# Dense expert gates built by accumulating scatters into a zeroed DRAM table, with SBUF retention and dense-phase tiling resized to match

A Trainium2 kernel in Tile, reviewed for correctness before it was run.

## The reference

~~~python
import math
import jax, jax.numpy as jnp
from jax import lax
import numpy as np
D_MODEL = 1024
BATCH = 1
SEQ = 512
DEPTH = 1
N_HEADS = 16
N_KV_HEADS = 2
GROUP = N_HEADS // N_KV_HEADS
HEAD_DIM = 64
WINDOW = 128
BLOCK = 128
ATTN_SCALE = 1.0 / math.sqrt(HEAD_DIM)
NEG_INF = -1e30
POOL_WINDOWS = (2, 4, 8, 16)
N_POOL_GROUPS = len(POOL_WINDOWS)
POOL_GROUP = 128
POOL_W = N_POOL_GROUPS * POOL_GROUP
Q_W = N_HEADS * HEAD_DIM
KV_W = N_KV_HEADS * HEAD_DIM
IN_W = Q_W + 2 * KV_W + POOL_W + 2 * D_MODEL
SPLITS = (Q_W, Q_W + KV_W, Q_W + 2 * KV_W, Q_W + 2 * KV_W + POOL_W, Q_W + 2 * KV_W + POOL_W + D_MODEL)
PEER_HEADS = 8
N_KEYS = 128
N_EXPERTS = N_KEYS * N_KEYS
D_KEY = 256
D_HALF = D_KEY // 2
PEER_TOPK = 16
PEER_CHUNK = 128
EPS = 1e-5
kernel_name = 'hybrid_swa_pool_peer_block'
def rmsnorm(x, g):
    xf = x.astype(jnp.float32)
    y = xf * lax.rsqrt(jnp.mean(xf * xf, axis=-1, keepdims=True) + EPS)
    return (y * g.astype(jnp.float32)).astype(x.dtype)
def sliding_window_attention(q, k, v, sinks):
    b, s = q.shape[0], q.shape[1]
    nblk = s // BLOCK
    kp = jnp.pad(k, ((0, 0), (BLOCK, 0), (0, 0), (0, 0)))
    vp = jnp.pad(v, ((0, 0), (BLOCK, 0), (0, 0), (0, 0)))
    qb = q.reshape(b, nblk, BLOCK, N_KV_HEADS, GROUP, HEAD_DIM).swapaxes(0, 1)
    sink = sinks.astype(jnp.float32).reshape(1, N_KV_HEADS, GROUP, 1, 1)
    def one_block(args):
        i, qi = args
        start = i * BLOCK
        kb = lax.dynamic_slice_in_dim(kp, start, 2 * BLOCK, axis=1)
        vb = lax.dynamic_slice_in_dim(vp, start, 2 * BLOCK, axis=1)
        sc = jnp.einsum('bqhgd,bkhd->bhgqk', qi, kb).astype(jnp.float32) * ATTN_SCALE
        qpos = start + jnp.arange(BLOCK)
        kpos = start - BLOCK + jnp.arange(2 * BLOCK)
        rel = qpos[:, None] - kpos[None, :]
        mask = (rel >= 0) & (rel < WINDOW) & (kpos[None, :] >= 0)
        sc = jnp.where(mask, sc, NEG_INF)
        sc = jnp.concatenate([sc, jnp.broadcast_to(sink, sc.shape[:-1] + (1,))], axis=-1)
        p = jax.nn.softmax(sc, axis=-1)[..., :-1]
        return jnp.einsum('bhgqk,bkhd->bqhgd', p.astype(vb.dtype), vb)
    o = lax.map(one_block, (jnp.arange(nblk), qb))
    return o.swapaxes(0, 1).reshape(b, s, Q_W)
def multiscale_pool(p, w_grp, scale):
    b, s = p.shape[0], p.shape[1]
    pf = p.astype(jnp.float32).reshape(b, s, N_POOL_GROUPS, POOL_GROUP)
    c = jnp.cumsum(pf, axis=1)
    t1 = jnp.arange(1, s + 1, dtype=jnp.float32)
    outs = []
    for j, w in enumerate(POOL_WINDOWS):
        cj = c[:, :, j]
        lag = jnp.pad(cj, ((0, 0), (w, 0), (0, 0)))[:, :s]
        cnt = jnp.minimum(t1, float(w))[None, :, None]
        outs.append((cj - lag) / cnt - pf[:, :, j])
    pooled = jnp.stack(outs, axis=2).astype(p.dtype)
    y = jnp.einsum('bsgc,gcd->bsgd', pooled, w_grp).reshape(b, s, POOL_W)
    return y * scale
def peer(xn, w_query, sub_keys, u_tab, v_tab):
    b, s, d = xn.shape
    xt = xn.reshape((b * s) // PEER_CHUNK, PEER_CHUNK, d)
    def chunk(xc):
        c = xc.shape[0]
        q = (xc @ w_query).reshape(c, PEER_HEADS, 2, D_HALF)
        sc = jnp.einsum('chpd,hpkd->chpk', q, sub_keys).astype(jnp.float32)
        sv, si = lax.top_k(sc, PEER_TOPK)
        cand = (sv[:, :, 0, :, None] + sv[:, :, 1, None, :]).reshape(c, PEER_HEADS, PEER_TOPK * PEER_TOPK)
        cidx = (si[:, :, 0, :, None] * N_KEYS + si[:, :, 1, None, :]).reshape(c, PEER_HEADS, PEER_TOPK * PEER_TOPK)
        fv, fi = lax.top_k(cand, PEER_TOPK)
        idx = jnp.take_along_axis(cidx, fi, axis=-1)
        g = jax.nn.softmax(fv, axis=-1)
        u = u_tab[idx]
        a = jax.nn.gelu(jnp.einsum('chkd,cd->chk', u, xc).astype(jnp.float32), approximate=False)
        vv = v_tab[idx]
        return jnp.einsum('chk,chkd->cd', (g * a).astype(vv.dtype), vv)
    return lax.map(chunk, xt).reshape(b, s, d)
def setup_inputs(seed: int = 0) -> dict:
    key = jax.random.key(seed)
    ks = jax.random.split(key, 16)
    f32 = jnp.float32
    L = DEPTH
    nrm = lambda k, shape, std: jax.random.normal(k, shape, f32) * std
    return {
        'x': jax.random.normal(ks[0], (BATCH, SEQ, D_MODEL), f32),
        'ln_mix_g': 1.0 + nrm(ks[1], (L, D_MODEL), 0.05),
        'w_in': nrm(ks[2], (L, D_MODEL, IN_W), D_MODEL ** -0.5),
        'b_in': nrm(ks[3], (L, IN_W), 0.02),
        'attn_sinks': nrm(ks[4], (L, N_HEADS), 0.5),
        'w_attn_up': nrm(ks[5], (L, Q_W, D_MODEL), Q_W ** -0.5),
        'w_pool_grp': nrm(ks[6], (L, N_POOL_GROUPS, POOL_GROUP, POOL_GROUP), POOL_GROUP ** -0.5),
        'pool_scale': 1.0 + nrm(ks[7], (L, POOL_W), 0.1),
        'w_pool_up': nrm(ks[8], (L, POOL_W, D_MODEL), POOL_W ** -0.5),
        'w_o': nrm(ks[9], (L, D_MODEL, D_MODEL), D_MODEL ** -0.5),
        'ln_ffn_g': 1.0 + nrm(ks[10], (L, D_MODEL), 0.05),
        'w_query': nrm(ks[11], (L, D_MODEL, PEER_HEADS * D_KEY), D_MODEL ** -0.5),
        'sub_keys': nrm(ks[12], (L, PEER_HEADS, 2, N_KEYS, D_HALF), D_HALF ** -0.5),
        'u_experts': nrm(ks[13], (L, N_EXPERTS, D_MODEL), D_MODEL ** -0.5),
        'v_experts': nrm(ks[14], (L, N_EXPERTS, D_MODEL), PEER_HEADS ** -0.5),
        'ln_final_g': 1.0 + nrm(ks[15], (D_MODEL,), 0.05),
    }
def reference(x, ln_mix_g, w_in, b_in, attn_sinks, w_attn_up, w_pool_grp, pool_scale, w_pool_up, w_o,
              ln_ffn_g, w_query, sub_keys, u_experts, v_experts, ln_final_g):
    b, s, _ = x.shape
    h = x
    for l in range(DEPTH):
        xn = rmsnorm(h, ln_mix_g[l])
        z = xn @ w_in[l] + b_in[l]
        q, k, v, pz, ga, gp = jnp.split(z, SPLITS, axis=-1)
        q = q.reshape(b, s, N_KV_HEADS, GROUP, HEAD_DIM)
        k = k.reshape(b, s, N_KV_HEADS, HEAD_DIM)
        v = v.reshape(b, s, N_KV_HEADS, HEAD_DIM)
        y_a = sliding_window_attention(q, k, v, attn_sinks[l]) @ w_attn_up[l]
        y_p = multiscale_pool(pz, w_pool_grp[l], pool_scale[l]) @ w_pool_up[l]
        merged = jax.nn.sigmoid(ga) * y_a + jax.nn.sigmoid(gp) * y_p
        h = h + merged @ w_o[l]
        h = h + peer(rmsnorm(h, ln_ffn_g[l]), w_query[l], sub_keys[l], u_experts[l], v_experts[l])
    return rmsnorm(h, ln_final_g)
_drawn_inputs = setup_inputs
def setup_inputs(seed=0):
    import zlib
    import numpy as np
    out = dict(_drawn_inputs(seed))
    spreads = {}
    factors = {'b_in': 2.749, 'attn_sinks': 8.0}
    for name, (base, spread) in spreads.items():
        noise = np.random.default_rng([zlib.crc32(name.encode()), seed]).standard_normal(out[name].shape)
        drawn = base * np.exp(spread * noise) if base else spread * noise
        out[name] = __import__('jax').numpy.asarray(drawn.astype(out[name].dtype))
    for name, factor in factors.items():
        out[name] = (out[name] * factor).astype(out[name].dtype)
    return out
~~~

## The kernel before

This version passed the check below.

Parts that the change does not touch are left out, as marked.

~~~python
from contextlib import ExitStack
import numpy as np
import concourse.bass as bass
import concourse.bacc as bacc
import concourse.tile as tile
from concourse import mybir
from concourse.bass_utils import run_bass_kernel_spmd
from concourse.masks import make_identity
F32 = mybir.dt.float32
F32R = mybir.dt.float32r
I32 = mybir.dt.int32
U32 = mybir.dt.uint32
AF = mybir.ActivationFunctionType
ALU = mybir.AluOpType
AX = mybir.AxisListType
P = 128
D = 1024
KD = D // P
SEQ = 512
NBLK = SEQ // P
TQ = 256
HEADS = 16
NEG = -1e30
WINDOWS = (2, 4, 8, 16)
PH = 8
TOPK = 16
NKEY = 128
SEGS = ((0, 1, 16, 0), (1, 1, 8, 16), (2, 1, 5, 24), (3, 1, 4, 29), (4, 1, 3, 33), (5, 3, 2, 36), (8, 8, 1, 42))
NCAND = 50
FEW = ((0, 1, 8, 0, 0), (1, 1, 4, 16, 8), (2, 1, 2, 24, 12), (3, 1, 2, 29, 14), (4, 1, 1, 33, 16), (5, 1, 1, 36, 17),
       (6, 1, 1, 38, 18), (7, 1, 1, 40, 19))
NFEW = 20
EPS = 1e-5
LOW = -3e38
GB = 0
LB = 1
VB = 2
NV = 2
TU = SEQ - P
NT = TU // P
TD = NV * P
TG = 16
NG = TD // TG
AJ = 4
NI = 8
R_A = 3.8
LAG = 8
T_Z, T_A, T_O, T_W, T_S = 7.0, 0.5, 2.0, 1.2, 0.0
BEHIND = 3
HP = 400
U_S = 4
LOOK = 2
KEEP = 4
HELD = (42, 50)
SC = 1.4
RAW, ROWS, WB = 3, 5, 3
class Layer:
    def __init__(self, ctx, tc, a):
        self.ctx, self.tc, self.nc, self.a = ctx, tc, tc.nc, a
        nc = self.nc
        self.c = self.pool("const", 1)
        self.s = self.pool("small", 2)
        self.w = self.pool("wstream", 2)
        self.rows = self.pool("rows", ROWS, side="right", reuse_waits="tile")
        self.work, self.owed = [], 0.0
        self.xs = ExitStack()
        self.x = self.xs.enter_context(tc.tile_pool(name="xpair", bufs=1, side="right"))
        c = self.c
        self.ident = c.tile([P, P], F32, name="ident")
        make_identity(nc, self.ident)
        self.eps = c.tile([P, 1], F32, name="eps")
        nc.vector.memset(self.eps, EPS)
        nc.scalar.activation(self.s.tile([P, 1], F32, name="sd"), self.eps, AF.Sqrt)
        self.hg = c.tile([P, D], F32, name="hg")
        self.natg = c.tile([P, D], F32, name="natg")
        self.svg = c.tile([P, 16, TOPK], F32, name="svg")
        self.sig = c.tile([P, 16, TOPK], U32, name="sig")
        self.eig = c.tile([P, P], I32, name="eig")
        self.gwg = c.tile([P, P], F32, name="gwg")
        self.hspill = nc.dram_tensor("hspill", (NBLK - 1, P, D), F32, kind="Internal").ap()
        self.ahead = nc.dram_tensor("ahead", (NKEY, P, TD), F32, kind="Internal").ap()
        self.late = nc.dram_tensor("late", (NKEY * P * P, 1), F32, kind="Internal").ap()
        self.spill = nc.dram_tensor("spill", (NG, P, NKEY, TG), F32, kind="Internal").ap()
    def consts(self):
        a = self.a
        self.pscale = self.const("pscale", a["pool_scale"], [P, 4])
        self.wgrp = self.const("wgrp", a["w_pool_grp"], [P, 4, P])
        self.icnt = self.const("icnt", a["icnt"].partition_broadcast(P), [P, 4, 16])
        self.fewpos = self.const("fewpos", a["fewpos"].partition_broadcast(P), [P, NFEW])
        self.iota = self.const("iota", a["iota"].partition_broadcast(P), [P, P])
        self.tok = self.c.tile([P, 1], I32, name="tok")
        self.nc.sync.dma_start(out=self.tok, in_=a["tok"])
    def pool(self, name, bufs, **kw):
        return self.ctx.enter_context(self.tc.tile_pool(name=name, bufs=bufs, **kw))
    def const(self, name, src, shape):
        t = self.c.tile(shape, F32, name=name)
        self.nc.sync.dma_start(out=t, in_=src)
        return t
    def split(self, src, hi, lo):
        self.nc.scalar.copy(hi, src)
        self.low(src, hi, lo)
    def mm3(self, out, l, r, first, last):
        mm = self.nc.tensor.matmul
        mm(out, lhsT=l[0], rhs=r[0], start=first, stop=False)
        mm(out, lhsT=l[0], rhs=r[1], start=False, stop=False)
        mm(out, lhsT=l[1], rhs=r[0], start=False, stop=last)
    def low(self, src, hi, lo):
        self.lowered = self.nc.vector.tensor_tensor(lo, src, hi.bitcast(F32), op=ALU.subtract).ins
    def weights(self, src, late=False):
        raw, hi, lo = (self.w.tile([P, D], t, name="w" + n, tag="w" + n, bufs=b)
                       for n, t, b in (("r", F32, RAW), ("h", F32R, WB), ("l", F32R, WB)))
        self.nc.sync.dma_start(out=raw, in_=src)
        self.nc.scalar.copy(hi, raw)
        if not late:
            self.low(raw, hi, lo)
            return hi, lo
# ... lines 117 to 119 left out
    def fetch(self, name, i, look=LOOK):
        while self.keys and len(self.ready) <= look:
            n, j = self.keys.pop(0)
            self.ready.append(((n, j), self.weights(self.a[n][j])))
        key, w = self.ready.pop(0)
        assert key == (name, i)
        return w
    def norm(self, x, g, out):
        nc = self.nc
        ss = self.s.tile([P, 1], F32, name="ss")
        nc.scalar.activation(out, x, AF.Square, accum_out=ss)
        sd = self.s.tile([P, 1], F32, name="sd")
        nc.scalar.activation(sd, ss, AF.Sqrt, bias=self.eps, scale=1.0 / D)
        r = self.s.tile([P, 1], F32, name="r")
        nc.vector.reciprocal(r, sd)
        nc.vector.scalar_tensor_tensor(out, x, r, g, op0=ALU.mult, op1=ALU.mult)
    def transpose_split(self, x, n, hi, lo):
        nc = self.nc
        ps = self.big([P, n, P], "tr")
        for k in range(n):
            nc.tensor.transpose(ps[:, k, :], x[:, k * P:(k + 1) * P], self.ident)
        self.split(ps, hi, lo)
    def pair(self, pool, tag, nt=TU):
        return tuple(pool.tile([P, KD, nt], F32R, name=tag + n, tag=tag + n, bufs=1) for n in "hl")
    def psum(self, ctx, name, nbig):
        self.ps = ctx.enter_context(self.tc.tile_pool(name=name, bufs=1, space=bass.MemoryType.PSUM))
        self.nbig, self.nmm = nbig, 8 - 2 * nbig
    def big(self, shape, name):
        return self.ps.tile(shape, F32, name=name, tag="big", bufs=self.nbig)
    def mm_tile(self, n):
        return self.ps.tile([P, n], F32, name="mm", tag="mm", bufs=self.nmm)
# ... lines 151 to 165 left out
    def zq(self, mp, qs, xn, f):
        if f % 2 == 0:
            qs[f // 2] = mp.tile([P, 2, TU], F32, name="q", tag="q", bufs=3)
        return self.z_block(f, xn, qs[f // 2][:, f % 2, :])
    def tick(self, amount):
        for w in self.work:
            if not w.done:
# ... lines 173 to 175 left out
    def lead(self, mp, t2, t4, kT, vn, carry, g, prologue, rest, others):
        nc, a = self.nc, self.a
        one = self.m.tile([P, 3, KD, P], F32, name="mh", tag="mh", bufs=1)
        two = self.m.tile([P, 24, P], F32, name="ml", tag="ml", bufs=1)
        xT, att, mT = one[:, 0], one[:, 1], one[:, 2]
        gates, qa = two[:, :16], two[:, 16:]
        yT = mp.tile([P, 4, P], F32, name="yh", tag="yh", bufs=1)
        def raw(src):
            w = self.rows.tile([P, D], F32, name="row", tag="row")
            nc.sync.dma_start(out=w, in_=src)
            return w
        def mm(ps, w, x, nk=KD):
            for k in range(nk):
                nc.tensor.matmul(ps, lhsT=w[:, k * P:(k + 1) * P], rhs=x[:, k, :], start=k == 0, stop=k == nk - 1)
        def z(f, dst, w=None):
            if w is None:
                w = raw(a["w_in"][f])
            ps = self.mm_tile(P)
            mm(ps, w, xT)
            self.copied = nc.scalar.activation(dst, ps, AF.Identity, bias=self.b_in[:, f:f + 1])
        def across(src):
            ps = self.big([P, KD, P], "tr")
            for k in range(KD):
# ... lines 199 to 270 left out
        subk = mp.tile([P, 16, P], F32, name="sk", tag="sk", bufs=1)
# ... lines 272 to 294 left out
    def mixing(self, mp, xn):
# ... lines 296 to 307 left out
        def t2():
            return mp.tile([P, TU + 16], F32, name="t2", tag="t2", bufs=7)
        def t4():
            return mp.tile([P, D], F32, name="t4", tag="t4", bufs=4)
# ... lines 312 to 323 left out
        self.mask = mp.tile([P, 2 * P], F32, name="mask", bufs=1)
        kT = mp.tile([P, 2, SEQ], F32, name="kT", bufs=1)
        vn = mp.tile([P, NBLK, P], F32, name="vn", bufs=1)
        carry = mp.tile([P, 4, 16], F32, name="carry", bufs=1)
        xin = mp.tile([P, NT, D], F32, name="xin", tag="al")
        nat = mp.tile([P, NT, D], F32, name="xnat", tag="ah")
# ... lines 330 to 340 left out
        def room():
            t = mp.tile([P, 2048], F32, name="sk", tag="sk", bufs=1)
            at = 0
            def take(n, shape, dt=F32):
                nonlocal at
                size = int(np.prod(shape[1:]))
# ... lines 347 to 353 left out
            return take
        def eq(shape):
            v = t4()[:, :int(np.prod(shape[1:]))]
            return v.rearrange("p (a b c) -> p a b c", a=shape[1], b=shape[2])
# ... lines 358 to 380 left out
        yp = tuple(mp.tile([P, 4, TU], F32R, name="y" + n, tag="y" + n, bufs=1) for n in "hl")
        gates = {}
        def gate(f):
            gates[f] = t2()[:, :TU]
            return self.z_block(f, xn, gates[f])
# ... lines 386 to 442 left out
    def attention(self, t4, b, quad, q, tq, kT, vn, put):
# ... lines 444 to 453 left out
        def t(n):
            return self.s.tile([P, 2, 2], F32, name=n)
# ... lines 456 to 515 left out
    def residual(self, wp, mg, xn2):
        nc = self.nc
        nat = {}
        g = wp.tile([P, D], F32, name="gf")
        nc.scalar.dma_start(out=g, in_=self.a["ln_ffn_g"][0].partition_broadcast(P))
        wo = {0: self.fetch("w_o", 0)}
        def load(k):
            raw = self.w.tile([P, D], F32, name="wr", tag="wr", bufs=RAW)
            nc.sync.dma_start(out=raw, in_=self.a["w_o"][k])
            wo[k] = [wp.tile([P, D], F32R, name=f"wo{z}{k}") for z in "hl"]
            self.split(raw, *wo[k])
        def project(blocks):
            ps = [self.big([P, 2, 512], "ho") for _ in blocks]
            for k in range(KD):
# ... lines 530 to 532 left out
                for j, b in enumerate(blocks):
                    sl = slice((b - 1) * P, b * P)
                    for n in range(2):
                        c = slice(n * 512, (n + 1) * 512)
                        self.mm3(ps[j][:, n, :], (mg[0][:, k, sl], mg[1][:, k, sl]),
                                 (wo[k][0][:, c], wo[k][1][:, c]), k == 0, k == KD - 1)
            for j, b in enumerate(blocks):
                hb = wp.tile([P, D], F32, name="hb", tag="hb", bufs=2)
                nc.sync.dma_start(out=hb, in_=self.a["x"][0, b * P:(b + 1) * P, :])
                nc.vector.tensor_tensor(hb, ps[j].rearrange("p a b -> p (a b)"), hb, op=ALU.add)
                nc.sync.dma_start(out=self.hspill[b - LB], in_=hb)
                nat[b] = wp.tile([P, D], F32, name="nat", tag="nat", bufs=2)
                self.norm(hb, g, nat[b])
        def spread(blocks):
            for b in blocks:
                rows = slice((b - 1) * P, b * P)
                self.transpose_split(nat[b], KD, xn2[0][:, :, rows], xn2[1][:, :, rows])
        project((1, 2))
        project((3,))
        spread((1, 2, 3))
    def scores(self, xn2, tp, sv, si, subk):
        nc = self.nc
        r = range(4)
        lead, pss = {}, {}
        for i in range(2):
            w = self.weights(self.a["w_query"][i])
            lead[i] = w, self.project(w, xn2, slice(0, TQ))
        def match(i, qT):
            n = i - i % 4
            if i == n:
                pss[n] = [self.big([P, 2, 4, P], "pss") for _ in range(2)]
            for b in range(NT):
                nc.tensor.matmul(pss[n][b // 2][:, b % 2, i - n, :], lhsT=qT[:, b * P:(b + 1) * P], rhs=subk[:, i, :],
                                 start=True, stop=True)
            if i < n + 3:
                return
            for j in range(NT):
                b = LB + j
                sc = tp.tile([P, 4, P], F32, name="sc", tag="sc", bufs=2)
                nc.scalar.copy(sc, pss[n][j // 2][:, j % 2])
                self.top16([sc[:, i, :] for i in r], [sv[b][:, n + i, :] for i in r], [si[b][:, n + i, :] for i in r])
        last = None
        for i in range(16):
            qT = tp.tile([P, TU], F32, name="qT", tag="qT", bufs=2)
            if i in lead:
                w, ps = lead[i]
                nc.scalar.copy(qT[:, :TQ], ps)
                nc.scalar.copy(qT[:, TQ:], self.project(w, xn2, slice(TQ, TU)))
            else:
                nc.scalar.copy(qT, self.project(self.weights(self.a["w_query"][i]), xn2, slice(0, TU)))
            if i:
                match(i - 1, last)
            last = qT
            yield
        match(i, last)
    def top16(self, src, vals, idx):
        v = self.nc.vector
        for s, x in zip(src, vals):
            v.max(x[:, :8], s)
        for s, x, i in zip(src, vals, idx):
            v.max_index(i[:, :8], x[:, :8], s)
        for s, x in zip(src, vals):
            v.match_replace(s, x[:, :8], s, LOW)
        for s, x in zip(src, vals):
            v.max(x[:, 8:], s)
        for s, x, i in zip(src, vals, idx):
            v.max_index(i[:, 8:], x[:, 8:], s)
    def select(self, t, wide, sv, si, ei, g):
        nc = self.nc
        v = nc.vector
        sf = t("sf", [P, 16, TOPK])
        v.tensor_copy(sf, si)
        svp = sv.rearrange("p (h t) k -> p h t k", t=2)
        sfp = sf.rearrange("p (h t) k -> p h t k", t=2)
        v.tensor_scalar(sfp[:, :, 0, :], sfp[:, :, 0, :], float(NKEY), None, op0=ALU.mult)
        cv, ce = t("cv", [P, PH, NCAND]), t("ce", [P, PH, NCAND])
        for src, dst in ((svp, cv), (sfp, ce)):
            for a0, na, n, off in SEGS:
                v.tensor_tensor(dst[:, :, off:off + na * n].rearrange("p h (a b) -> p h a b", a=na),
                                src[:, :, 0, a0:a0 + na].unsqueeze(3).to_broadcast([P, PH, na, n]),
                                src[:, :, 1, :n].unsqueeze(2).to_broadcast([P, PH, na, n]), op=ALU.add)
        fv, fi = t("fv", [P, PH, TOPK]), t("fi", [P, PH, TOPK], U32)
        yield 5 * SC
        for n in range(0, PH, 4):
            r = range(n, n + 4)
            self.top16([cv[:, i, :] for i in r], [fv[:, i, :] for i in r], [fi[:, i, :] for i in r])
            yield 3 * SC
        ff, ef = t("ff", [P, PH, TOPK]), t("ef", [P, PH, TOPK])
        v.tensor_copy(ff, fi)
        g = g.rearrange("p (h k) -> p h k", h=PH)
        v.tensor_tensor(g, fv, fv[:, :, 0:1].to_broadcast([P, PH, TOPK]), op=ALU.subtract)
        few = t("few", [P, PH, NFEW])
        for a0, na, n, off, at in FEW:
            v.tensor_copy(few[:, :, at:at + na * n], ce[:, :, off:off + na * n])
        for k0, k1, nh, pos, cand in ((0, 8, 4, self.fewpos, few), (8, 16, 2, self.iota[:, :NCAND], ce)):
            nk, w = k1 - k0, cand.shape[2]
            for h in range(0, PH, nh):
                if k0 == 8 and h == 0:
                    nc.scalar.activation(g, g, AF.Exp)
                hs, shape = slice(h, h + nh), [P, nh, nk, w]
                eq = wide(shape)
                v.tensor_tensor(eq, pos.unsqueeze(1).unsqueeze(1).to_broadcast(shape),
                                ff[:, hs, k0:k1].unsqueeze(3).to_broadcast(shape), op=ALU.is_equal)
                v.tensor_tensor(eq, eq, cand[:, hs, :].unsqueeze(2).to_broadcast(shape), op=ALU.mult)
                v.reduce_sum(ef[:, hs, k0:k1], eq, axis=AX.X)
                yield (2.2 if k0 == 0 else 2.8) * SC
        v.tensor_copy(ei, ef.rearrange("p h k -> p (h k)"))
        den = t("gden", [P, PH])
        v.reduce_sum(den, g, axis=AX.X)
        v.reciprocal(den, den)
        v.tensor_tensor(g, g, den.unsqueeze(2).to_broadcast([P, PH, TOPK]), op=ALU.mult)
        yield SC
    def indices(self, tp, ei):
        v = self.nc.vector
        ij = tp.tile([P, 2, P], I32, name="ij", tag="ij", bufs=1)
        v.tensor_scalar(ij[:, 0, :], ei, 7, None, op0=ALU.arith_shift_right)
        v.tensor_scalar(ij[:, 1, :], ei, NKEY - 1, None, op0=ALU.bitwise_and)
        jf = tp.tile([P, 2, P], F32, name="jf", tag="jf", bufs=2)
        v.tensor_copy(jf[:, 0, :], ij[:, 0, :])
        v.tensor_scalar(jf[:, 1, :], ij[:, 1, :], -1.0, None, op0=ALU.mult)
        return jf
    def onehot(self, tp, c, jf, g):
        nc = self.nc
        v = nc.vector
        ps = self.mm_tile(3 * P)
        for n, src in enumerate((jf[:, 0, :], jf[:, 1, :], g)):
            nc.tensor.transpose(ps[:, n * P:(n + 1) * P], src, self.ident)
        yield 2
        tr = tp.tile([P, 4, P], F32, name="tr3", tag="tr3", bufs=1)
        v.tensor_copy(tr[:, :3, :].rearrange("p a b -> p (a b)"), ps)
        v.tensor_scalar(tr[:, 3, :], ps[:, 2 * P:], -1.0, None, op0=ALU.mult)
        iob = self.iota.unsqueeze(1).to_broadcast([P, 8, P])
        gs = {}
        def absolute(n):
            u = 8 * n
            ohj = tp.tile([P, 8, P], F32, name="ohj", tag="k4", bufs=4)
            for z in range(8):
                nc.scalar.activation(ohj[:, z, :], self.iota, AF.Abs, bias=tr[:, 1, u + z:u + z + 1])
            return ohj
        def build(n, ohj):
            u = 8 * n
            for z in range(8):
                nc.scalar.activation(ohj[:, z, :], ohj[:, z, :], AF.Relu, bias=tr[:, 2, u + z:u + z + 1],
                                     scale=tr[:, 3, u + z:u + z + 1])
            ohi = tp.tile([P, 8, P], F32, name="ohi", tag="k4", bufs=4)
            v.tensor_tensor(ohi, iob, tr[:, 0, u:u + 8].unsqueeze(2).to_broadcast([P, 8, P]), op=ALU.is_equal)
            return ohj, ohi
        def product(n, ohj, ohi):
            t0 = 8 * n % TG
            if t0 == 0:
                gs[0] = tp.tile([P, NKEY, TG], F32, name="gs", tag="gs", bufs=2)
            pg = self.big([P, 8, P], "pg")
            for z in range(8):
                nc.tensor.matmul(pg[:, z, :], lhsT=ohj[:, z, :], rhs=ohi[:, z, :], start=True, stop=True)
            nc.scalar.copy(gs[0][:, :, t0:t0 + 8].rearrange("p i t -> p t i"), pg)
            if t0 + 8 == TG:
                nc.sync.dma_start(out=self.spill[(c * P + 8 * n) // TG], in_=gs[0])
        last = None
        for n in range(P // 8):
            ohj = absolute(n)
            yield 2.4
            new = build(n, ohj)
            yield 3.2
            if last:
                product(n - 1, *last)
                yield 1.9
            last = new
        product(n, *last)
    def u_part(self, n, w, xn2):
        nc = self.nc
        ps = self.project(w, xn2, slice(0, TU))
        if n % AJ == 0:
            self.a1 = self.ga.tile([P, AJ, P], F32, name="a1", bufs=2)
        nc.scalar.activation(self.a1[:, n % AJ, :], ps[:, :P], AF.Gelu)
        if n % AJ == AJ - 1:
            nc.sync.dma_start(out=self.late.rearrange("(n j t) o -> n j (t o)", j=P, t=P)[n - AJ + 1:n + 1]
                              .rearrange("n j t -> j n t"), in_=self.a1)
        if self.room:
            self.room -= 1
            ga = self.held[n] = self.home.tile([P, TD], F32, name=f"gk{n}", bufs=1)
        else:
            ga = self.ga.tile([P, TD], F32, name="ga", tag="ga", bufs=4)
        nc.scalar.activation(ga, ps[:, P:], AF.Gelu)
        if n not in self.held:
            nc.sync.dma_start(out=self.ahead[n], in_=ga)
    def reload(self, n):
        if n in self.held:
            return self.held.pop(n)
        ga = self.ga.tile([P, TD], F32, name="gar", tag="gar", bufs=3)
        self.nc.sync.dma_start(out=ga, in_=self.ahead[n])
        return ga
    def gate_tile(self, n, q, parts=4):
        b = n // NI
        if q == 0:
            self.gts[b] = self.dp.tile([P, NG, NI, TG], F32, name="gt", tag="gt", bufs=2)
        s = slice(q * NG // parts, (q + 1) * NG // parts)
        self.nc.sync.dma_start(out=self.gts[b][:, s].rearrange("p g i t -> p g (i t)"),
                               in_=self.spill[s, :, n:n + NI, :].rearrange("g p i t -> p g (i t)"))
    def v_mm(self, n, w, v, acc):
        for c in range(NV):
            sl = slice(c * P, (c + 1) * P)
            for i in range(2):
                cl = slice(i * 512, (i + 1) * 512)
                self.mm3(acc[c][:, i, :], (w[0][:, sl], w[1][:, sl]), (v[0][:, cl], v[1][:, cl]),
                         n == 0, n == NKEY - 1)
    def mix(self, m):
        nc, dp, gts = self.nc, self.dp, self.gts
        ga = self.reload(m)
        if 0 < m % NI < 5 and m - m % NI + NI < NKEY:
            self.gate_tile(m - m % NI + NI, m % NI - 1)
        wf, wh, wl = (dp.tile([P, TD], t, name="w" + k, tag="wf" + k)
                      for k, t in (("f", F32), ("h", F32R), ("l", F32R)))
        yield
        nc.vector.tensor_tensor(wf.rearrange("p (g t) -> p g t", t=TG), ga.rearrange("p (g t) -> p g t", t=TG),
                                gts[m // NI][:, :, m % NI, :], op=ALU.mult)
        nc.scalar.copy(wh, wf)
        self.ws[m] = (wh, wl)
        yield
        self.low(wf, wh, wl)
    def v_load(self, m):
        self.vs[m], low = self.weights(self.a["v_experts"][m * P:(m + 1) * P, :], late=True)
        return low
    def open_dense(self):
        self.ws, self.vs, self.gts = {}, {}, {}
        v_low = self.v_load(0)
        for q in range(4):
            self.gate_tile(0, q)
        step = self.mix(0)
        next(step)
        def finish():
            v_low()
# ... lines 764 to 766 left out
    def dense(self, acc, fetch):
        rate = PH * TOPK / (NKEY - 3 - LAG)
        for n in range(NKEY):
            m = n + 1
            if m < NKEY:
                step = self.mix(m)
                next(step)
                next(step)
                v_low = self.v_load(m)
                if m >= LAG:
                    fetch.spend(rate)
                next(step, None)
                v_low()
            self.v_mm(n, self.ws.pop(n), self.vs.pop(n), acc)
    def rows_of(self, tab, ei, s):
        t = self.rows.tile([P, D], F32, name="row", tag="row")
        self.nc.gpsimd.indirect_dma_start(out=t, out_offset=None, in_=tab,
                                          in_offset=bass.IndirectOffsetOnAxis(ap=ei[:, s:s + 1], axis=0))
        return t
    def gather_late(self, ei, ea, g, z):
        nc = self.nc
        act = self.dp.tile([P, PH * TOPK], F32, name="act1", bufs=1)
        def elem(s):
            nc.gpsimd.indirect_dma_start(out=act[:, s:s + 1], out_offset=None, in_=self.late,
                                         in_offset=bass.IndirectOffsetOnAxis(ap=ea[:, s:s + 1], axis=0))
        for k in range(TOPK):
            elem(k)
        yield 1
        for h in range(PH):
            hs = slice(h * TOPK, (h + 1) * TOPK)
            nc.vector.tensor_tensor(act[:, hs], act[:, hs], g[:, hs], op=ALU.mult)
            for s in range(h * TOPK, (h + 1) * TOPK):
                if h + 1 < PH:
                    elem(s + TOPK)
                v = self.rows_of(self.a["v_experts"], ei, s)
                nc.vector.scalar_tensor_tensor(z, v, act[:, s:s + 1], z, op0=ALU.mult, op1=ALU.add)
                yield 1
    def gather(self, xn, ei, g):
        nc, a = self.nc, self.a
        act = self.s.tile([P, PH * TOPK], F32, name="act")
        z = self.hg
        lag = TOPK + BEHIND
        def dot(s):
            u = self.rows_of(a["u_experts"], ei, s)
            nc.vector.scalar_tensor_tensor(u, u, 1.0, xn, op0=ALU.mult, op1=ALU.mult, accum_out=act[:, s:s + 1])
        def add(s):
            v = self.rows_of(a["v_experts"], ei, s)
            nc.vector.scalar_tensor_tensor(z, v, act[:, s:s + 1], z, op0=ALU.mult, op1=ALU.add)
        for i in range(PH * TOPK + lag):
            if i < PH * TOPK:
                dot(i)
                yield 1
            if i >= lag and (i - lag) % TOPK == 0:
                hs = slice(i - lag, i - lag + TOPK)
                nc.scalar.activation(act[:, hs], act[:, hs], AF.Gelu)
                nc.vector.tensor_tensor(act[:, hs], act[:, hs], g[:, hs], op=ALU.mult)
            if i >= lag:
                add(i - lag)
                yield 1
    def final(self, b, y, g, acc=None):
        nc = self.nc
        t = self.rows.tile([P, D], F32, name="fin", tag="row")
        ss = self.s.tile([P, 2], F32, name="ssf")
        sd, r = (self.s.tile([P, 1], F32, name=n) for n in ("sdf", "rf"))
        halves = [slice(i * 512, (i + 1) * 512) for i in range(2)]
        for i, c in enumerate(halves):
            if acc is not None:
                nc.vector.tensor_tensor(y[:, c], acc[:, i, :], y[:, c], op=ALU.add)
            nc.scalar.activation(t[:, c], y[:, c], AF.Square, accum_out=ss[:, i:i + 1])
        nc.vector.tensor_tensor(ss[:, :1], ss[:, :1], ss[:, 1:], op=ALU.add)
        nc.scalar.activation(sd, ss[:, :1], AF.Sqrt, bias=self.eps, scale=1.0 / D)
        nc.vector.reciprocal(r, sd)
        for c in halves:
            nc.vector.scalar_tensor_tensor(t[:, c], y[:, c], r, g[:, c], op0=ALU.mult, op1=ALU.mult)
            nc.sync.dma_start(out=self.a["out"][0, b * P:(b + 1) * P, c], in_=t[:, c])
    def run(self):
        nc, tc, a = self.nc, self.tc, self.a
        xn2 = self.pair(self.x, "x")
        with tc.tile_pool(name="merged", bufs=1) as self.m:
            with ExitStack() as ps, tc.tile_pool(name="mixing", bufs=1) as mp:
# ... lines 847 to 849 left out
            with tc.tile_pool(name="wo", bufs=1, reuse_waits="tile") as wp:
                self.residual(wp, mg, xn2)
        fetch = self.work[-1]
        self.ga = self.pool("ga", 2, reuse_waits="tile")
        self.held, self.home, self.room = {}, self.ga, KEEP
        with tc.tile_pool(name="route", bufs=1, side="right", reuse_waits="tile") as tp:
            def pool(b):
                return self.ga if b == LB else tp
            def small(n, shape, dt=F32):
                return tp.tile(shape, dt, name=n, tag=n, bufs=1)
            def wide(shape):
                return tp.tile(shape, F32, name="eq", tag="k4", bufs=4)
            late_blocks = range(LB, NBLK)
            sv = {b: tp.tile([P, 16, TOPK], F32, name=f"sv{b}") for b in late_blocks}
            si = {b: tp.tile([P, 16, TOPK], U32, name=f"si{b}") for b in late_blocks}
            ei = {b: pool(b).tile([P, P], I32, name=f"ei{b}", bufs=1) for b in late_blocks}
            gw = {b: pool(b).tile([P, P], F32, name=f"gw{b}", bufs=1) for b in late_blocks}
            ea = self.ga.tile([P, P], I32, name="ea", bufs=1)
            jf = {}
            def choose(b):
                yield from self.select(small, wide, sv[b], si[b], ei[b], gw[b])
                if b >= VB:
                    jf[b] = self.indices(tp, ei[b])
                else:
                    nc.vector.tensor_scalar(ea, ei[b], 7, None, op0=ALU.logical_shift_left)
                    nc.vector.tensor_tensor(ea, ea, self.tok.to_broadcast([P, P]), op=ALU.bitwise_or)
                yield 1
            def spread(b):
                yield from self.onehot(tp, b - VB, jf[b], gw[b])
            ahead = 0
            def part():
                nonlocal ahead
                with tc.high_priority(HP):
                    w = self.weights(a["u_blocks"][ahead])
                    after = self.lowered
                self.u_part(ahead, w, xn2)
                ahead += 1
                return after
            with tc.tile_pool(name="score", bufs=1, side="right", reuse_waits="tile") as sp:
                subk = sp.tile([P, 16, P], F32, name="subk")
                nc.scalar.dma_start(out=subk, in_=a["sub_keys"])
                for i, _ in enumerate(self.scores(xn2, sp, sv, si, subk)):
                    if i % U_S == U_S - 1:
                        part()
                    self.tick(T_S)
            self.home, self.room = self.pool("held", 1, reuse_waits="tile"), HELD[0]
            bg = Background(choose(2), choose(3), spread(2), choose(LB), spread(3))
            rate = (2 * PH * TOPK - fetch.spent) / (NKEY - ahead - 4)
            while not bg.done:
                after = part()
                with tc.issue_after(after):
                    bg.spend(R_A)
                    fetch.spend(rate)
        self.home, self.room = self.pool("more", 1, reuse_waits="tile"), HELD[1]
        while ahead < NKEY:
            with tc.issue_after(part()):
                fetch.spend(rate)
        fetch.spend(1e9)
        self.xs.close()
        with tc.tile_pool(name="dense", bufs=2, reuse_waits="tile") as self.dp:
            dp = self.dp
            acc = [self.big([P, 2, 512], "acc") for _ in range(NV)]
            gf = dp.tile([P, D], F32, name="gfin", bufs=1)
            nc.sync.dma_start(out=gf, in_=a["ln_final_g"].partition_broadcast(P))
            h1 = dp.tile([P, D], F32, name="h1", bufs=1)
            nc.sync.dma_start(out=h1, in_=self.hspill[0])
            mix = self.open_dense()
            late = Background(self.gather_late(ei[LB], ea, gw[LB], h1))
            late.spend(0.01)
            mix()
            self.final(GB, self.hg, gf)
            with tc.manual_schedule(engines={mybir.EngineType.PE, mybir.EngineType.DVE, mybir.EngineType.Activation, mybir.EngineType.Pool}):
                self.dense(acc, late)
            late.spend(1e9)
            self.final(LB, h1, gf)
            for c in range(NV):
                hb = self.w.tile([P, D], F32, name="hb", tag="wr", bufs=RAW)
                nc.sync.dma_start(out=hb, in_=self.hspill[VB - LB + c])
                self.final(VB + c, hb, gf, acc[c])
class Background:
    def __init__(self, *steps):
        self.queue, self.credit, self.spent = list(steps), 0.0, 0.0
    def add(self, steps):
        self.queue.append(steps)
    @property
    def done(self):
        return not self.queue
    def spend(self, amount):
        self.credit += amount
        while self.credit > 0 and self.queue:
            cost = next(self.queue[0], None)
            if cost is None:
                self.queue.pop(0)
            else:
                self.credit -= cost
                self.spent += cost
def blocks(w):
    k, n = w.shape[0] // P, w.shape[1] // P
    return w.reshape(k, P, n, P).transpose(2, 1, 0, 3).reshape(n, P, k * P)
def kernel(**inputs):
    x = {k: np.asarray(v) for k, v in inputs.items()}
    f = np.float32
    q, c = np.arange(P)[:, None], np.arange(2 * P)[None, :]
    rel = q + P - c
    t = np.arange(16)
    arrays = {
        "x": x["x"],
# ... lines 957 to 969 left out
        "u_experts": x["u_experts"][0],
        "u_blocks": x["u_experts"][0].reshape(NKEY, P, KD, P).transpose(0, 3, 2, 1).reshape(NKEY, P, D),
        "v_experts": x["v_experts"][0],
        "mask": np.where((rel >= 0) & (rel < P), 0.0, NEG).astype(f),
        "icnt": np.array([[1.0 / min(i + 1, w) for i in t] for w in WINDOWS], f),
        "iota": np.arange(P, dtype=f),
        "tok": np.arange(P, dtype=np.int32)[:, None],
        "fewpos": np.concatenate([np.arange(off, off + na * n) for _, na, n, off, _ in FEW]).astype(f),
    }
    arrays = {k: np.ascontiguousarray(v) for k, v in arrays.items()}
    nc = bacc.Bacc("TRN2", target_bir_lowering=False, num_devices=1)
    a = {k: nc.dram_tensor(k, v.shape, mybir.dt.from_np(v.dtype), kind="ExternalInput").ap() for k, v in arrays.items()}
    a["out"] = nc.dram_tensor("out", (1, SEQ, D), F32, kind="ExternalOutput").ap()
# ... lines 983 to 987 left out
~~~

## The change

The gate matrix for the two dense token blocks was built from one-hot tiles, PE products and PSUM copies, then spilled. This version zeroes a DRAM table laid out as (key 1, key 2, token) and adds each softmax weight to its element with a GpSimd indirect DMA. Heads run one after another because two heads may pick the same expert for a token, while the sixteen picks of one head run together through views declared disjoint. The room this frees keeps more Gelu tiles in SBUF, and the dense phase reads contiguous 256-token gate rows.

~~~diff
--- before.py
+++ after.py
@@ -3,8 +3,9 @@
 import concourse.bass as bass
 import concourse.bacc as bacc
 import concourse.tile as tile
 from concourse import mybir
+from concourse.bass_types import dram_disjoint_views
 from concourse.bass_utils import run_bass_kernel_spmd
 from concourse.masks import make_identity
 F32 = mybir.dt.float32
 F32R = mybir.dt.float32r
@@ -38,21 +39,21 @@
 NV = 2
 TU = SEQ - P
 NT = TU // P
 TD = NV * P
-TG = 16
-NG = TD // TG
+NZ = 16
 AJ = 4
-NI = 8
+NI = 4
 R_A = 3.8
 LAG = 8
 T_Z, T_A, T_O, T_W, T_S = 7.0, 0.5, 2.0, 1.2, 0.0
 BEHIND = 3
 HP = 400
+R_S = 1.5
 U_S = 4
 LOOK = 2
 KEEP = 4
-HELD = (42, 50)
+HELD = (64, 60)
 SC = 1.4
 RAW, ROWS, WB = 3, 5, 3
 class Layer:
     def __init__(self, ctx, tc, a):
@@ -79,17 +80,18 @@
         self.gwg = c.tile([P, P], F32, name="gwg")
         self.hspill = nc.dram_tensor("hspill", (NBLK - 1, P, D), F32, kind="Internal").ap()
         self.ahead = nc.dram_tensor("ahead", (NKEY, P, TD), F32, kind="Internal").ap()
         self.late = nc.dram_tensor("late", (NKEY * P * P, 1), F32, kind="Internal").ap()
-        self.spill = nc.dram_tensor("spill", (NG, P, NKEY, TG), F32, kind="Internal").ap()
+        self.gate = nc.dram_tensor("gate", (NKEY * P * TD, 1), F32, kind="Internal").ap()
+        self.parts = dram_disjoint_views(self.gate, NV * TOPK)
     def consts(self):
         a = self.a
         self.pscale = self.const("pscale", a["pool_scale"], [P, 4])
         self.wgrp = self.const("wgrp", a["w_pool_grp"], [P, 4, P])
         self.icnt = self.const("icnt", a["icnt"].partition_broadcast(P), [P, 4, 16])
         self.fewpos = self.const("fewpos", a["fewpos"].partition_broadcast(P), [P, NFEW])
         self.iota = self.const("iota", a["iota"].partition_broadcast(P), [P, P])
-        self.tok = self.c.tile([P, 1], I32, name="tok")
+        self.tok = self.c.tile([P, NV], I32, name="tok")
         self.nc.sync.dma_start(out=self.tok, in_=a["tok"])
     def pool(self, name, bufs, **kw):
         return self.ctx.enter_context(self.tc.tile_pool(name=name, bufs=bufs, **kw))
     def const(self, name, src, shape):
@@ -583,8 +585,13 @@
             if i:
                 match(i - 1, last)
             last = qT
             yield
+            if i == 0:
+                zero = tp.tile([P, D * 2], F32, name="zero", bufs=1)
+                nc.vector.memset(zero, 0.0)
+                blank = self.gate.rearrange("(a p f) o -> a p (f o)", p=P, f=D * 2)
+            nc.sync.dma_start(out=blank[i], in_=zero)
         match(i, last)
     def top16(self, src, vals, idx):
         v = self.nc.vector
         for s, x in zip(src, vals):
@@ -641,64 +648,24 @@
         v.reduce_sum(den, g, axis=AX.X)
         v.reciprocal(den, den)
         v.tensor_tensor(g, g, den.unsqueeze(2).to_broadcast([P, PH, TOPK]), op=ALU.mult)
         yield SC
-    def indices(self, tp, ei):
-        v = self.nc.vector
-        ij = tp.tile([P, 2, P], I32, name="ij", tag="ij", bufs=1)
-        v.tensor_scalar(ij[:, 0, :], ei, 7, None, op0=ALU.arith_shift_right)
-        v.tensor_scalar(ij[:, 1, :], ei, NKEY - 1, None, op0=ALU.bitwise_and)
-        jf = tp.tile([P, 2, P], F32, name="jf", tag="jf", bufs=2)
-        v.tensor_copy(jf[:, 0, :], ij[:, 0, :])
-        v.tensor_scalar(jf[:, 1, :], ij[:, 1, :], -1.0, None, op0=ALU.mult)
-        return jf
-    def onehot(self, tp, c, jf, g):
-        nc = self.nc
-        v = nc.vector
-        ps = self.mm_tile(3 * P)
-        for n, src in enumerate((jf[:, 0, :], jf[:, 1, :], g)):
-            nc.tensor.transpose(ps[:, n * P:(n + 1) * P], src, self.ident)
-        yield 2
-        tr = tp.tile([P, 4, P], F32, name="tr3", tag="tr3", bufs=1)
-        v.tensor_copy(tr[:, :3, :].rearrange("p a b -> p (a b)"), ps)
-        v.tensor_scalar(tr[:, 3, :], ps[:, 2 * P:], -1.0, None, op0=ALU.mult)
-        iob = self.iota.unsqueeze(1).to_broadcast([P, 8, P])
-        gs = {}
-        def absolute(n):
-            u = 8 * n
-            ohj = tp.tile([P, 8, P], F32, name="ohj", tag="k4", bufs=4)
-            for z in range(8):
-                nc.scalar.activation(ohj[:, z, :], self.iota, AF.Abs, bias=tr[:, 1, u + z:u + z + 1])
-            return ohj
-        def build(n, ohj):
-            u = 8 * n
-            for z in range(8):
-                nc.scalar.activation(ohj[:, z, :], ohj[:, z, :], AF.Relu, bias=tr[:, 2, u + z:u + z + 1],
-                                     scale=tr[:, 3, u + z:u + z + 1])
-            ohi = tp.tile([P, 8, P], F32, name="ohi", tag="k4", bufs=4)
-            v.tensor_tensor(ohi, iob, tr[:, 0, u:u + 8].unsqueeze(2).to_broadcast([P, 8, P]), op=ALU.is_equal)
-            return ohj, ohi
-        def product(n, ohj, ohi):
-            t0 = 8 * n % TG
-            if t0 == 0:
-                gs[0] = tp.tile([P, NKEY, TG], F32, name="gs", tag="gs", bufs=2)
-            pg = self.big([P, 8, P], "pg")
-            for z in range(8):
-                nc.tensor.matmul(pg[:, z, :], lhsT=ohj[:, z, :], rhs=ohi[:, z, :], start=True, stop=True)
-            nc.scalar.copy(gs[0][:, :, t0:t0 + 8].rearrange("p i t -> p t i"), pg)
-            if t0 + 8 == TG:
-                nc.sync.dma_start(out=self.spill[(c * P + 8 * n) // TG], in_=gs[0])
-        last = None
-        for n in range(P // 8):
-            ohj = absolute(n)
-            yield 2.4
-            new = build(n, ohj)
-            yield 3.2
-            if last:
-                product(n - 1, *last)
-                yield 1.9
-            last = new
-        product(n, *last)
+    def scatter(self, c, ea, g):
+        sync, order = (mybir.DependencyInfo(k, mybir.DependencyReason.DATA)
+                       for k in (mybir.DependencyClass.Sync, mybir.DependencyClass.NoSync))
+        last = []
+        for h in range(PH):
+            now = []
+            for k in range(TOPK):
+                s = h * TOPK + k
+                ins = self.nc.gpsimd.indirect_dma_start(
+                    out=self.parts[c * TOPK + k], out_offset=bass.IndirectOffsetOnAxis(ap=ea[:, s:s + 1], axis=0),
+                    in_=g[:, s:s + 1], in_offset=None, compute_op=ALU.add).ins
+                for p in now[:1] if now else last:
+                    self.tc.add_manual_dep(ins, p.name, order if now else sync, reason="one head after the other")
+                now.append(ins)
+                yield 1
+            last = now
     def u_part(self, n, w, xn2):
         nc = self.nc
         ps = self.project(w, xn2, slice(0, TU))
         if n % AJ == 0:
@@ -723,12 +690,12 @@
         return ga
     def gate_tile(self, n, q, parts=4):
         b = n // NI
         if q == 0:
-            self.gts[b] = self.dp.tile([P, NG, NI, TG], F32, name="gt", tag="gt", bufs=2)
-        s = slice(q * NG // parts, (q + 1) * NG // parts)
-        self.nc.sync.dma_start(out=self.gts[b][:, s].rearrange("p g i t -> p g (i t)"),
-                               in_=self.spill[s, :, n:n + NI, :].rearrange("g p i t -> p g (i t)"))
+            self.gts[b] = self.dp.tile([P, NI, TD], F32, name="gt", tag="gt", bufs=2)
+        s = slice(q * NI // parts, (q + 1) * NI // parts)
+        self.nc.sync.dma_start(out=self.gts[b][:, s],
+                               in_=self.gate.rearrange("(n p t) o -> p n (t o)", p=P, t=TD)[:, n + s.start:n + s.stop])
     def v_mm(self, n, w, v, acc):
         for c in range(NV):
             sl = slice(c * P, (c + 1) * P)
             for i in range(2):
@@ -737,15 +704,14 @@
                          n == 0, n == NKEY - 1)
     def mix(self, m):
         nc, dp, gts = self.nc, self.dp, self.gts
         ga = self.reload(m)
-        if 0 < m % NI < 5 and m - m % NI + NI < NKEY:
-            self.gate_tile(m - m % NI + NI, m % NI - 1)
+        if m - m % NI + NI < NKEY:
+            self.gate_tile(m - m % NI + NI, m % NI)
         wf, wh, wl = (dp.tile([P, TD], t, name="w" + k, tag="wf" + k)
                       for k, t in (("f", F32), ("h", F32R), ("l", F32R)))
         yield
-        nc.vector.tensor_tensor(wf.rearrange("p (g t) -> p g t", t=TG), ga.rearrange("p (g t) -> p g t", t=TG),
-                                gts[m // NI][:, :, m % NI, :], op=ALU.mult)
+        nc.vector.tensor_tensor(wf, ga, gts[m // NI][:, m % NI], op=ALU.mult)
         nc.scalar.copy(wh, wf)
         self.ws[m] = (wh, wl)
         yield
         self.low(wf, wh, wl)
@@ -852,31 +818,26 @@
         fetch = self.work[-1]
         self.ga = self.pool("ga", 2, reuse_waits="tile")
         self.held, self.home, self.room = {}, self.ga, KEEP
         with tc.tile_pool(name="route", bufs=1, side="right", reuse_waits="tile") as tp:
-            def pool(b):
-                return self.ga if b == LB else tp
             def small(n, shape, dt=F32):
                 return tp.tile(shape, dt, name=n, tag=n, bufs=1)
             def wide(shape):
-                return tp.tile(shape, F32, name="eq", tag="k4", bufs=4)
+                return tp.tile(shape, F32, name="eq", tag="k4", bufs=3)
             late_blocks = range(LB, NBLK)
             sv = {b: tp.tile([P, 16, TOPK], F32, name=f"sv{b}") for b in late_blocks}
             si = {b: tp.tile([P, 16, TOPK], U32, name=f"si{b}") for b in late_blocks}
-            ei = {b: pool(b).tile([P, P], I32, name=f"ei{b}", bufs=1) for b in late_blocks}
-            gw = {b: pool(b).tile([P, P], F32, name=f"gw{b}", bufs=1) for b in late_blocks}
-            ea = self.ga.tile([P, P], I32, name="ea", bufs=1)
-            jf = {}
+            ei, gw, ea = ({b: self.ga.tile([P, P], t, name=f"{n}{b}", bufs=1) for b in late_blocks}
+                          for n, t in (("ei", I32), ("gw", F32), ("ea", I32)))
+            spread = Turns()
             def choose(b):
                 yield from self.select(small, wide, sv[b], si[b], ei[b], gw[b])
+                c = max(b - VB, 0)
+                nc.vector.tensor_scalar(ea[b], ei[b], 7 if b == LB else 8, None, op0=ALU.logical_shift_left)
+                nc.vector.tensor_tensor(ea[b], ea[b], self.tok[:, c:c + 1].to_broadcast([P, P]), op=ALU.bitwise_or)
                 if b >= VB:
-                    jf[b] = self.indices(tp, ei[b])
-                else:
-                    nc.vector.tensor_scalar(ea, ei[b], 7, None, op0=ALU.logical_shift_left)
-                    nc.vector.tensor_tensor(ea, ea, self.tok.to_broadcast([P, P]), op=ALU.bitwise_or)
+                    spread.queue.append(self.scatter(c, ea[b], gw[b]))
                 yield 1
-            def spread(b):
-                yield from self.onehot(tp, b - VB, jf[b], gw[b])
             ahead = 0
             def part():
                 nonlocal ahead
                 with tc.high_priority(HP):
@@ -892,19 +853,23 @@
                     if i % U_S == U_S - 1:
                         part()
                     self.tick(T_S)
             self.home, self.room = self.pool("held", 1, reuse_waits="tile"), HELD[0]
-            bg = Background(choose(2), choose(3), spread(2), choose(LB), spread(3))
+            bg = Background(choose(2), choose(3), choose(LB))
             rate = (2 * PH * TOPK - fetch.spent) / (NKEY - ahead - 4)
             while not bg.done:
                 after = part()
                 with tc.issue_after(after):
                     bg.spend(R_A)
                     fetch.spend(rate)
+                    spread.spend(R_S)
         self.home, self.room = self.pool("more", 1, reuse_waits="tile"), HELD[1]
+        late = (NV * PH * TOPK - spread.spent) / (NKEY - ahead - 4)
         while ahead < NKEY:
             with tc.issue_after(part()):
                 fetch.spend(rate)
+                spread.spend(late)
+        spread.spend(1e9)
         fetch.spend(1e9)
         self.xs.close()
         with tc.tile_pool(name="dense", bufs=2, reuse_waits="tile") as self.dp:
             dp = self.dp
@@ -913,9 +878,9 @@
             nc.sync.dma_start(out=gf, in_=a["ln_final_g"].partition_broadcast(P))
             h1 = dp.tile([P, D], F32, name="h1", bufs=1)
             nc.sync.dma_start(out=h1, in_=self.hspill[0])
             mix = self.open_dense()
-            late = Background(self.gather_late(ei[LB], ea, gw[LB], h1))
+            late = Background(self.gather_late(ei[LB], ea[LB], gw[LB], h1))
             late.spend(0.01)
             mix()
             self.final(GB, self.hg, gf)
             with tc.manual_schedule(engines={mybir.EngineType.PE, mybir.EngineType.DVE, mybir.EngineType.Activation, mybir.EngineType.Pool}):
@@ -942,8 +907,22 @@
                 self.queue.pop(0)
             else:
                 self.credit -= cost
                 self.spent += cost
+class Turns(Background):
+    def spend(self, amount):
+        self.credit = min(self.credit + amount, 1e9)
+        while self.credit > 0 and self.queue:
+            cost = next(self.queue[0], None)
+            if cost is None:
+                self.queue.pop(0)
+                continue
+            self.credit -= cost
+            self.spent += cost
+            if self.spent % TOPK == 0:
+                self.queue.append(self.queue.pop(0))
+        if not self.queue:
+            self.credit = min(self.credit, 0)
 def blocks(w):
     k, n = w.shape[0] // P, w.shape[1] // P
     return w.reshape(k, P, n, P).transpose(2, 1, 0, 3).reshape(n, P, k * P)
 def kernel(**inputs):
@@ -972,9 +951,9 @@
         "v_experts": x["v_experts"][0],
         "mask": np.where((rel >= 0) & (rel < P), 0.0, NEG).astype(f),
         "icnt": np.array([[1.0 / min(i + 1, w) for i in t] for w in WINDOWS], f),
         "iota": np.arange(P, dtype=f),
-        "tok": np.arange(P, dtype=np.int32)[:, None],
+        "tok": np.arange(P, dtype=np.int32)[:, None] + P * np.arange(NV, dtype=np.int32)[None, :],
         "fewpos": np.concatenate([np.arange(off, off + na * n) for _, na, n, off, _ in FEW]).astype(f),
     }
     arrays = {k: np.ascontiguousarray(v) for k, v in arrays.items()}
     nc = bacc.Bacc("TRN2", target_bir_lowering=False, num_devices=1)
~~~

## The check

The check is the build for the chip, then a run in the instruction-level simulator with its race detector on. The run must end, and the outputs must be finite and agree with the reference within bounds. The ways it can end:

A. it passes
B. a data race: two accesses to the same memory (SBUF, PSUM or DRAM) that nothing orders, a PSUM bank conflict among them
C. a semaphore race: a wait that different increments can meet, or an increment or clear that is not ordered with a wait and can change what the wait sees
D. deadlock or hang: instructions wait on each other for ever, whether the build finds the cycle, the simulator stops, or the run times out
E. NaN or inf turns up in an output or on the way
F. wrong values: finite, but they differ from the reference by more than the check allows
G. a read of memory that was never written or still holds another tile's data, or an access out of bounds
H. the build refuses the kernel: no space, an operand or instruction that the hardware rules do not allow, or a check of the builder such as low-precision accumulation
I. the chip stops the program with an error

## The review, before the run

**Scatter against scatter.** One DMA carries 128 tokens, and `ea` ends in the token number, so its destinations are unique. Within a head, the sixteen picks of a token are different experts, so the sixteen DMAs are disjoint. The two blocks differ in the token bits.

Heads can collide: about 28·256/16384 = 0.44 collisions per token. The Trainium skill's "DMA: Bandwidth & Descriptors" says an accumulate loses another write that lands between its read and its write, so heads must be separated by completion.
- The first DMA of a head takes a `sync` edge to all sixteen in `last`.
- The other fifteen take an `order` edge to `now[:1]`. They follow it on the same in-order Pool queue, after its waits.
- `add_manual_dep(ins, p.name, ...)` points from the later to the earlier instruction, so no cycle arises.
- `Turns` rotates whenever `spent % TOPK == 0`, which is a head boundary. `last` lives inside each generator, so alternating blocks does not break the chain.

An exact fp32 tie that made `max_index` repeat an index would break disjointness inside a head. That is improbable.

**Zeroing, scatter, reading.** `blank` has 4194304/(128·2048) = 16 slabs. The statement after `yield` runs for i = 0..15, the last one when the generator is resumed to finish, so all 16 MiB are written. Both zeroing and `gate_tile` go through `self.gate`, while the scatters go through `self.parts`. Their order depends on `dram_disjoint_views` conflicting with its base while separating only the views from each other. The name and use suggest this, but no shown line proves it. `spread.spend(1e9)` issues every remaining scatter before the dense phase is traced.

**Addresses.** `ei << 8 | (p + 128c)` is at most 16383·256 + 255 = 4194303, the last element. The reader's `"(n p t) o -> p n (t o)"` puts key 2 on partitions and the token innermost. This matches `ga`, whose columns are blocks 2 and 3, and also the `v_experts` rows. Block 1 keeps shift 7 and column 0 of `tok`. Duplicate experts sum as in the reference, since the activation depends only on token and expert.

**Lifetimes.** The scatters outlive the route pool, and `ei`, `gw` and `ea` now sit in `self.ga`, which persists. `zero` is in the score pool, whose release Tile tracks.

**Gate ring.** `gt` has two slots of four keys. At m = 4b, part 0 of block b+1 reuses the slot of block b−1. That slot's last reader is the multiply of m−1, already traced. `open_dense` loads block 0 fully and part 0 of block 1. All four parts of each block are loaded before use.

**SBUF, with numbers.** The background work now costs 3·39.64 = 118.92. At 3.8 a trip that is 32 trips, so `held` takes 32 tiles of 1 KiB, not 64. After 36 parts, `more` takes 60 and 32 go to DRAM.

In that phase, in bytes:
- constants about 15000, small about 1800, weight stream 36864
- rows 20480, x pair 24576
- `ga` 19968, held 32768, more 61440

This is near 212900 against about 208 KiB, the usable figure on the skill's "SBUF — State Buffer" page. The margin is within the error from hidden lines. The old route phase comes to about 211600 by the same count. Sixty is just what would fit, which looks like a tuned value. The dense phase is smaller: it frees 24576 and opens 23040.

**Safe in a line each.** `k4` is now 3200 bytes in three slots, used only by `wide`. No PSUM tag changes except removals. `tok` is `[128, 2]` int32 in both places. `Turns` with an empty queue keeps no credit. The 16 scatters of a head resemble the existing 16-element gather in `gather_late`. Accumulation is issued from GpSimd, as required.

Least trusted is the SBUF total in the last u phase, then the ordering between base and disjoint views.

A 68%, B 11%, C 2%, D 3%, E 1%, F 3%, G 2%, H 9%, I 1%.

Forecast: A

## The result

The version passed the check.

## An earlier try

An earlier version of this change read memory that it had not written, or went out of bounds:

~~~text
RuntimeError: Attempt to read data for sbuf tensor gt_11501 (id: 1434) accessed memory that's potentially conflicting with
  - xl_86 (line 145, 
~~~

From that version to this one:

~~~diff
--- before.py
+++ after.py
@@ -699,20 +699,20 @@
         for c in range(NV):
             sl = slice(c * P, (c + 1) * P)
             for i in range(2):
                 cl = slice(i * 512, (i + 1) * 512)
                 self.mm3(acc[c][:, i, :], (w[0][:, sl], w[1][:, sl]), (v[0][:, cl], v[1][:, cl]),
                          n == 0, n == NKEY - 1)
     def mix(self, m):
         nc, dp, gts = self.nc, self.dp, self.gts
         ga = self.reload(m)
-        if 0 < m % NI < 5 and m - m % NI + NI < NKEY:
-            self.gate_tile(m - m % NI + NI, m % NI - 1)
+        if m - m % NI + NI < NKEY:
+            self.gate_tile(m - m % NI + NI, m % NI)
         wf, wh, wl = (dp.tile([P, TD], t, name="w" + k, tag="wf" + k)
                       for k, t in (("f", F32), ("h", F32R), ("l", F32R)))
         yield
         nc.vector.tensor_tensor(wf, ga, gts[m // NI][:, m % NI], op=ALU.mult)
         nc.scalar.copy(wh, wf)
         self.ws[m] = (wh, wl)
         yield
         self.low(wf, wh, wl)
     def v_load(self, m):
~~~

## Why

**Gate ring: the place an earlier try decides.** With `NI = 4` and `parts=4`, `gate_tile(n, q)` covers `slice(q * NI // parts, (q + 1) * NI // parts)`, which is one key. Each block of four keys therefore needs q = 0, 1, 2 and 3.

The final `mix` calls `self.gate_tile(m - m % NI + NI, m % NI)` on every trip up to m = 123. Trips m = 0..3 load keys 4..7, trips 4..7 load keys 8..11, and trips 120..123 load keys 124..127. The guard `m - m % NI + NI < NKEY` stops it from m = 124. `open_dense` loads block 0 through `for q in range(4)`, and trip 0 there opens the next tile.

The earlier try kept the old guard, `if 0 < m % NI < 5`, with `m % NI - 1`. That was right for `NI = 8`, where residues 1..4 give parts 0..3. With `NI = 4` the residues stop at 3, so only parts 0..2 were loaded.

Row 3 of every block after the first was then never written. Counted by the code, the first read of such a row is the multiply at m = 7. Block 1 takes the second `gt` slot, which no dense tile had used before. The tool message fits: a read of `gt` met bytes that conflict with `xl`, a name that matches the closed `xn2` pair.

**Reuse of a slot.** At m = 4b part 0 of block b+1 takes the slot of block b−1. The last reader of that slot is the multiply of m = 4b−1, which stands earlier in the code, so the release waits for it.

**Zero, scatter, read.** The sixteen `blank[i]` stores cover 16·128·2048 = 4194304 elements, the whole table. `ea` reaches at most 16383·256 + 255 = 4194303. `spread.spend(1e9)` leaves no scatter unissued before the dense loads are traced. A missing slab would have put an accumulate on never-written memory (not run).

**Head against head.** Sixteen picks of one head for one token are distinct experts, apart from an exact tie, and the low bits of `ea` hold the token. Two heads can pick the same expert, about 0.44 times per token if picks are uniform. The first DMA of a head carries a `sync` edge to all of `last`, and the others follow it through `order` on the Pool queue. Weakening that edge could lose an addend, because an accumulate reads its destination and writes it later (not run).

**Space.** The build placed all pools, so the tiles made under `HELD = (64, 60)` fit; by the count above that is 32 and 60 tiles, not 64 and 60. The true margin is not shown.

**Not settled.** No run leaves out the `sync` edge, or shows by itself that the views from `dram_disjoint_views` conflict with their base. The clean run and the matching values are consistent with both readings above, but only the repair of the gate loads is isolated by a pair of runs.

## On a chip

The simulator pass leaves open whether accumulating scatters of consecutive heads stay apart on silicon. The Trainium skill's "DMA: Bandwidth & Descriptors" says nothing holds the bytes between an accumulate's read and its write, and that only the full completion count orders two DMAs. The code asks Tile for that wait through its `sync` edge. The same page warns that DMAs in flight on one semaphore can fill each other's count, and the printed code does not show which semaphores these DMAs use; no chip run is shown.

## The review in hindsight

The forecast was right. The addresses, the sixteen zero slabs and the head chain were counted out and hold, and the trip counts behind the SBUF estimate (32 and 60 retained tiles, 32 sent to DRAM) follow from the code.

The step that carried the result is "All four parts of each block are loaded before use." It is true, but it rests there without its count. The new index expression and the smaller `NI` changed together, and the earlier try failed in exactly this place: with the old residue guard, part 3 of each later block was never fetched. Writing out q for m = 0..3, and the last block at m = 120..123, would have closed it with numbers.

The review gave its least trust to the SBUF total, then to the ordering between the base and its views. Its space estimate had next to no margin, against a constants figure given only as "about 15000". It said the margin lay within its error, so that estimate could not decide either way.

## What to carry to other kernels

When a block size changes, write out again every loop that loads a block piece by piece: list the piece loaded on each trip and check that the list covers the whole block, for the first, a middle and the last block. A guard written as a range of residues can silently drop the last piece when the modulus shrinks. In the simulator the unwritten rows show up where an instruction such as the multiply here reads them: as a conflict if the bytes still belong to an earlier tile.
